# A change to a kernel

A Trainium2 kernel in raw Bass. Each change is traced through the code before it is run; then its result is given, and at the end why.

## The inputs

From the reference program:

~~~python
D_MODEL = 1024
BATCH = 1
SEQ = 512
DEPTH = 2
DEC_BATCH = 1
DEC_SEQ = 64
PAST_LEN = 1024
CHUNK = 64
N_PREV_CHUNKS = 8
N_BAND = N_PREV_CHUNKS + 1
BAND_ROWS = N_PREV_CHUNKS * CHUNK
D_MIX = D_MODEL
HEADS_A = 8
HEAD_DIM_A = 64
WIDTH_A = HEADS_A * HEAD_DIM_A
HEADS_R = 4
HEAD_DIM_R = 128
WIDTH_R = HEADS_R * HEAD_DIM_R
N_PROJ = 3 * WIDTH_A + 4 * WIDTH_R
REL_CLIP = 2 * CHUNK
D_FF = -(-8 * D_MODEL // (3 * 256)) * 256
ROPE_BASE = 10000.0
RMS_EPS = 1e-6
GN_EPS = 1e-5
NEG_INF = -1e30
kernel_name = "hybrid_band_attn_retention_stream_step"
_drawn_inputs = setup_inputs
def setup_inputs(seed: int = 0) -> dict:
    key = jax.random.key(seed)
    ks = jax.random.split(key, 16)
    a_rows = min(BAND_ROWS, PAST_LEN)
    nrm = lambda k, shape, s: jax.random.normal(k, shape, jnp.float32) * s
    return {
        "x_prompt": nrm(ks[0], (BATCH, SEQ, D_MODEL), 1.0),
        "x_sample": nrm(ks[1], (DEC_BATCH, DEC_SEQ, D_MODEL), 1.0),
        "cache_a_k": nrm(ks[2], (DEPTH, DEC_BATCH, a_rows, HEADS_A, HEAD_DIM_A), 1.0),
        "cache_a_v": nrm(ks[3], (DEPTH, DEC_BATCH, a_rows, HEADS_A, HEAD_DIM_A), 1.0),
        "state_ret": nrm(ks[4], (DEPTH, DEC_BATCH, HEADS_R, HEAD_DIM_R, HEAD_DIM_R), 0.5),
        "norm_mix": 1.0 + nrm(ks[5], (DEPTH, D_MODEL), 0.02),
        "w_in": nrm(ks[6], (DEPTH, D_MODEL, N_PROJ), D_MODEL ** -0.5),
        "q_norm": 1.0 + nrm(ks[7], (DEPTH, HEAD_DIM_A), 0.02),
        "k_norm": 1.0 + nrm(ks[8], (DEPTH, HEAD_DIM_A), 0.02),
        "rel_table": nrm(ks[9], (DEPTH, HEADS_A, 2 * REL_CLIP + 1), 0.1),
        "ret_norm": 1.0 + nrm(ks[10], (DEPTH, WIDTH_R), 0.02),
        "w_out": nrm(ks[11], (DEPTH, D_MIX, D_MODEL), D_MIX ** -0.5),
        "norm_ffn": 1.0 + nrm(ks[12], (DEPTH, D_MODEL), 0.02),
        "w_gate": nrm(ks[13], (DEPTH, D_MODEL, D_FF), D_MODEL ** -0.5),
        "w_up": nrm(ks[14], (DEPTH, D_MODEL, D_FF), D_MODEL ** -0.5),
        "w_down": nrm(ks[15], (DEPTH, D_FF, D_MODEL), D_FF ** -0.5),
    }
def setup_inputs(seed=0):
    import zlib
    import numpy as np
    out = dict(_drawn_inputs(seed))
    spreads = {}
    factors = {'q_norm': 8.0,
     'k_norm': 2.693,
     'rel_table': 4.834,
     'ret_norm': 4.476,
     'norm_ffn': 2.759,
     'cache_a_k': 8.0,
     'cache_a_v': 8.0}
    for name, (base, spread) in spreads.items():
        noise = np.random.default_rng([zlib.crc32(name.encode()), seed]).standard_normal(out[name].shape)
        drawn = base * np.exp(spread * noise) if base else spread * noise
        out[name] = __import__('jax').numpy.asarray(drawn.astype(out[name].dtype))
    for name, factor in factors.items():
        out[name] = (out[name] * factor).astype(out[name].dtype)
    return out
~~~

## The kernel

This version passes the check below. Parts that the changes do not touch are left out, as marked.

~~~python
import concourse.bass as bass
from concourse import mybir
from contextlib import ExitStack
F32 = mybir.dt.float32
F32R = mybir.dt.float32r
ALU = mybir.AluOpType
ACT = mybir.ActivationFunctionType
P = 128
DEPTH = 2
D = 1024
KD = D // P
SEQ, DEC = 512, 64
TOK = SEQ + DEC
HALF = TOK // 2
QT = SEQ // P
TT = QT + 1
HA, DA = 8, 64
HR, DR = 4, 128
WA, WR = HA * DA, HR * DR
# ... lines 20 to 23 left out
FT = DFF // P // GROUPS
U_IN = (3 * WA + 4 * WR) // P
U_OUT = D // P
U_LAYER = U_IN + U_OUT + GROUPS * U_OUT
KH = KD // 2
SEVEN = 7
G_PROD = SEVEN * FT
RING = 2
# ... lines 32 to 34 left out
EV = RING + KD
# ... lines 36 to 50 left out
def tok(t):
    return slice(t * P, t * P + rows(t))
# ... lines 53 to 55 left out
    dims = [list(d) for d in ap.ap]
# ... lines 57 to 59 left out
    return bass.AP(tensor=ap.tensor, offset=ap.offset + step * (n - 1), ap=dims)
def build(nc, x_prompt, x_sample, cache_k, cache_v, state_in, norm_mix, w_in, q_norm, k_norm, rel_table,
# ... lines 62 to 64 left out
    with ctx:
        ROW = TOK * 4
        base = (nc.sbuf_base + 31) // 32 * 32
        A_X = base
        A_MIX = A_X + KD * ROW
        A_SH = A_MIX + 2 * KD * ROW
        A_W = A_SH + 2 * KD * ROW + 2 * FT * ROW
        UNIT = FT * P * 4
        A_ATT = A_W + 3 * RING * UNIT
# ... lines 74 to 76 left out
        def place(name, shape, dt, at):
            return nc.alloc_sbuf_tensor_at(name, shape, dt, offset=at)
        nc.alloc_sbuf_tensor("arena", [P, (A_MISC - base) // 4], F32)
        x = place("x", [P, KD, TOK], F32, A_X)
        mix = place("mix", [P, KD, 2, TOK], F32R, A_MIX)
        qk = place("qk", [P, 2 * WA // P, TOK], F32, A_SH)
# ... lines 83 to 87 left out
        vt = place("vt", [P, 4, TOK], F32, A_SH + 12 * ROW)
        qk_ret = place("qk_ret", [P, 8, TOK], F32, A_SH + 16 * ROW)
        A_T = A_SH + 24 * ROW
        va = place("va", [P, TT, WA], F32, A_T)
# ... lines 92 to 117 left out
        assert A_FIRST + 2 * KD * P * 4 <= A_ACT + 2 * FT * ROW
        mix_sq = qk_ret
        next_sq = place("next_sq", [P, KD, TOK], F32, A_SH)
        SLOT = KH * P * 4
        A_HI = A_W + 4 * SLOT
        A_LO = A_HI + 6 * SLOT
        A_RAW2 = A_MIX + 2 * KD * ROW - 4 * SLOT
        assert A_LO + 6 * SLOT <= A_ATT and 3 * KH * 2 * HROW <= 2 * KD * ROW - 4 * SLOT
# ... lines 126 to 131 stand in the diff
        lo_down = [place(f"lo_down{i}", [P, FT, P], F32R, A_LO + DOWN_AT * i) for i in range(RING)]
        pair_raw = [place(f"pair_raw{i}", [P, 2, 2, KH * P], F32, at) for i, at in enumerate((A_W, A_RAW2))]
        first_raw = place("first_raw", [P, 2, 2, KH * P], F32, A_FIRST)
        A_PAIR = A_ATT + 4 * SLOT
        FACTORS = ("S2", "S1", "A11", "A12", "S3", "S4")
        f_hi = {name: place(f"hi_{name}", [P, KH, P], F32R, A_HI + SLOT * i) for i, name in enumerate(FACTORS)}
        f_lo = {name: place(f"lo_{name}", [P, KH, P], F32R, A_LO + SLOT * i) for i, name in enumerate(FACTORS)}
        f_hi["A22"] = place("hi_A22", [P, KH, P], F32R, A_PAIR)
        f_lo["A22"] = place("lo_A22", [P, KH, P], F32R, A_PAIR + SLOT)
        w_sum = {name: place(f"sum_{name}", [P, KH * P], F32, at) for name, at in (
            ("S1", A_STRIP), ("S2", A_STRIP + SLOT), ("S3", A_PAIR + 2 * SLOT), ("S4", A_PAIR + 3 * SLOT))}
# ... lines 143 to 151 left out
        sc = place("sc", [P, RING, 2, SEQ], F32, A_ATT)
        pt = place("pt", [P, RING, 2, SEQ], F32, A_ATT + RING * 2 * SEQ * 4)
        work = place("work", [P, 3, TOK], F32, A_ATT)
        swap = place("swap", [P, TOK], F32, A_ATT + RING * 2 * SEQ * 4)
        p_ret = place("p_ret", [P, RING, TOK], F32, A_ATT)
        qd = place("qd", [P, RING, TOK - P], F32, A_ATT + RING * TOK * 4)
        o_tok = place("o_tok", [P, RING, TT, P], F32, A_ATT + RING * 2 * SEQ * 4)
        s_run = place("s_run", [P, RING, QT - 1, DR], F32, A_ATT + RING * 2 * SEQ * 4 + RING * TT * P * 4)
        assert RING * (2 * TOK - P) <= RING * 2 * SEQ and RING * (TT * P + (QT - 1) * DR) <= RING * 2 * SEQ
        A_PT, W_A = A_ATT + RING * 2 * SEQ * 4, 3 * P
        pt_a = [place(f"pt_a{i}", [P, 2, W_A], F32, at) for i, at in enumerate((A_PT + 2 * W_A * 4, A_LO + 2 * SLOT))]
        pt_b = place("pt_b", [P, 2, W_A], F32, A_PT)
        pt_c = place("pt_c", [P, 2, SEQ], F32, A_HI + 2 * SLOT)
        pt_dec = place("pt_dec", [P, SEQ], F32, A_PT + 4 * W_A * 4)
        pt_own = place("pt_own", [P, P], F32, A_LO + 2 * SLOT + 2 * W_A * 4)
        assert 4 * W_A + SEQ <= 2 * RING * SEQ and 2 * SEQ * 4 <= 2 * SLOT and (2 * W_A + P) * 4 <= 2 * SLOT
        sc_dec = sc.rearrange("p r a b -> p r (a b)")
        strip_odd = place("strip_odd", [P, 2, STRIP], F32, A_STRIP)
        strips = (strip_even, strip_odd)
        att = [place(f"att{p}", [P, 2, TOK], F32R, at) for p, at in enumerate((A_T, A_T + 2 * ROW, A_S2, A_STRIP))]
        assert 2 * 2 * ROW <= TT * WA * 4 and 2 * ROW <= RING * STRIP * 4
# ... lines 173 to 178 left out
        inv = sb("inv", [P, TT])
# ... lines 180 to 188 left out
        ps = ctx.enter_context(nc.psum_tensor("ps", [P, 8, 512], F32))
        def sem(name):
            return ctx.enter_context(nc.semaphore(name))
        raw_loaded = [sem(f"raw_loaded{s}") for s in range(RING)]
        hi_done, lo_done, w_used, evacuated = sem("hi_done"), sem("lo_done"), sem("w_used"), sem("evacuated")
# ... lines 194 to 199 left out
        h_hi, h_lo, sq_done, sq_sum = sem("h_hi"), sem("h_lo"), sem("sq_done"), sem("sq_sum")
        half_ps, half_out = sem("half_ps"), sem("half_out")
        rms_stat, rms_root, rms_inv, rms_bcast, rms_row = (sem(n) for n in (
# ... lines 203 to 205 left out
        qk_stat, qk_root, qk_inv, qk_hi, qk_lo, qk_bcast, qk_normed = (sem(n) for n in (
            "qk_stat", "qk_root", "qk_inv", "qk_hi", "qk_lo", "qk_bcast", "qk_normed"))
        ret_ready, tok_ps, tok_evac, g_silu = (sem(n) for n in ("ret_ready", "tok_ps", "tok_evac", "g_silu"))
# ... lines 209 to 216 left out
        qbd_zero, qbd_ready, spread_in_sb, spread_set = sem("qbd_zero"), sem("qbd_ready"), sem("spread_in_sb"), sem("spread_set")
# ... lines 218 to 233 left out
        passed = {e.engine: sem(f"passed_{i}") for i, e in enumerate((nc.gpsimd, nc.scalar, nc.vector, nc.tensor, nc.sync))}
        y_ps, y_out = sem("y_ps"), sem("y_out")
        y_copied = [sem(f"y_copied{i}") for i in range(2)]
        y_last = sem("y_last")
        att_moved = sem("att_moved")
        rows_set = sem("rows_set")
        last_ps, last_x, qk_gains_in = sem("last_ps"), sem("last_x"), sem("qk_gains_in")
        y_rest_ps, y_rest_copied = sem("y_rest_ps"), sem("y_rest_copied")
        mix_gains_in, mix_gains_ps, mix_gains_set, rest_set, x_sample_in, x_head = (sem(n) for n in (
            "mix_gains_in", "mix_gains_ps", "mix_gains_set", "rest_set", "x_sample_in", "x_head"))
        x_rest_in = [sem(f"x_rest_in{s}") for s in range(1, KD // 2)]
        block = ctx.enter_context(nc.Block())
        ident = cst[:, C_ID:C_ID + P]
        cos, sin = cst[:, C_COS:C_COS + SEQ], cst[:, C_SIN:C_SIN + SEQ]
        def dense(s):
            return ps[:, 2 * s:2 * s + 2, 0:HALF]
        def halves(ap):
            return ap.rearrange("p (a b) -> p a b", a=2)
        def head_rows(h):
            return slice(DA * (h % 2), DA * (h % 2) + DA)
        def x_count(l, which):
            return U_LAYER * l + (RING if which == 0 else U_IN + EV)
        def wait_apart(eng, *waits):
            for semaphore, count in waits:
                eng.wait_ge(semaphore, count)
            eng.sem_inc(passed[eng.engine], 1)
# ... lines 260 to 265 stand in the diff
        OPERAND.update({name: (sums_b, i) for i, name in enumerate(("T2", "T3", "T4"))})
        FIRST_PAIRS = (("A11", "S1", "A12", "S2", "S4", "S3"), ("A11", "S1", "S2", "A12", "S4", "S3"))
        STEPS = ("A11", "A22", "S2", "S1", "A12", "S3", "S4")
        FACTOR_OF = {"A11": "B11", "A12": "B21", "A22": "T4", "S1": "T1", "S2": "T2", "S3": "T3", "S4": "B22"}
        class Pair:
            def __init__(self, i, off, g):
# ... lines 272 to 296 left out
        ITEMS_A = [(p, tiles) for p in range(PAIRS) for tiles in TILES_A]
        NA = len(ITEMS_A)
        STEPS_A = NA + 2
        FIRST_HALF = 3 * WA // P
# ... lines 301 to 304 left out
        assert FIRST_R == 2 * (UNITS_H - HR)
        NORM_ORDER = [j + 4 * i for j in range(4) for i in range(2)]
        def probs_home(p, tiles):
            return {0: pt_a[p % 2], 2: pt_b, 3: pt_c, QT: pt_dec}[tiles[0]]
        def ahead(k):
            return k % IA == 1 and IA < k < NA
        def opening(k):
            return ahead(k + 1)
        def score_bank(k):
            return 6 if ahead(k) else 2
        def keys_of(tiles):
# ... lines 316 to 322 stand in the diff
            return i % 2 if i < FIRST_R else 6 + i % 2
        def prompt_rows(ap, n):
            dims = [list(d) for d in ap.ap]
            return bass.AP(tensor=ap.tensor, offset=ap.offset, ap=[dims[0], [0, n]] + dims[1:])
        SPARE = HALF
        CUT = 3 * P
# ... lines 329 to 332 left out
        def ret_tok(t):
            return tok(t) if t < QT else LATE
        def tok_rows(group, t):
            return P if group == 2 else rows(t)
        @block.sync
        def _(sp):
            sp.dma_start(cst[:, C_ID:C_ID + P], const[:, C_ID:C_ID + P]).then_inc(ident_in, 16)
            def load(slot, n, src, dst, also=0):
                sp.wait_ge(hi_done, n + 1 + also)
                sp.wait_ge(lo_done, n + 1 + also)
                sp.dma_start(dst[slot][:], src).then_inc(raw_loaded[slot], 16)
            def load_in(l, c, s, also=0):
                load(s, U_LAYER * l + c + s,
                     w_in[l].rearrange("(k p) n -> p k n", p=P)[:, :, bass.ds((c + s) * P, P)], raw_of, also)
            for s in range(KD // 2):
                c = slice(2 * P * s, 2 * P * s + 2 * P)
                sp.dma_start(stage[:, 0:QT, c], x_prompt[0].rearrange("(t p) d -> p t d", p=P)[:, :, c]).then_inc(x_in[s], 16)
                if s == 0:
                    load_in(0, 0, 0, also=1)
                if s:
                    sp.dma_start(stage[0:DEC, QT, c], x_sample[0][:, c]).then_inc(x_rest_in[s - 1], 16)
            for l in range(DEPTH):
# ... lines 355 to 361 stand in the diff
                sp.wait_ge(tok_evac, 3 * TT * l + TT)
                sp.dma_start(nv_prompt[l, 0].rearrange("(t p) h d -> p t (h d)", p=P), va[:, 0:QT, :]).then_inc(va_out, 16)
                sp.dma_start(nv_sample[l, 0].rearrange("p h d -> p (h d)"), va[0:DEC, QT, :]).then_inc(va_out, 16)
                with sp.Fori(VALUES_AT // 2, U_IN // 2) as c2:
                    c = 2 * c2
                    for s in range(2):
                        load_in(l, c, s)
                def load_out(c, s):
                    load(s, U_LAYER * l + FIRST_OUT + c + s,
                         w_out[l].rearrange("(k p) n -> p k n", p=P)[:, :, bass.ds((c + s) * P, P)], raw_of)
# ... lines 372 to 374 left out
                wait_apart(sp, (evacuated, U_LAYER * l + U_IN + EV + 1))
                wait_apart(sp, (att_moved, 16 * PAIRS * (l + 1)))
# ... lines 377 to 383 left out
                for g in range(GROUPS):
# ... lines 385 to 392 left out
                    def load_next(n):
                        old = n.prev().prev()
                        wait_apart(sp, (f_lo_done, made + n.prev().at("A22") + 1))
                        wait_apart(sp, (w_summed, summed + old.count(4, 4)))
                        for i, w in enumerate((w_gate, w_up)):
                            load_pair(n, i, w)
                    if g:
                        wait_apart(sp, (lo_done, before + U_OUT))
                        for i, w in enumerate((w_gate, w_up)):
                            load_pair(Pair(0, 0, g), i, w)
                    if g == 0:
                        wait_apart(sp, (w_used, before + U_OUT))
                    else:
                        wait_apart(sp, (lo_done, before + U_OUT - 1))
# ... lines 407 to 421 left out
                    for s in range(2):
                        wait_apart(sp, (f_lo_done, made + (LAST.at("A22") if s == 0 else G_PROD - 1) + 1))
                        wait_apart(sp, (w_summed, summed + 4 * (FT - 1 + s)))
# ... lines 425 to 429 left out
            for c in range(KD - 1):
                cols = slice(P * c, P * c + P)
                sp.wait_ge(y_copied[0], c + 1)
                sp.dma_start(y_tok[:, :, cols], stage[:, 0:QT, cols]).then_inc(y_out, 16)
                sp.wait_ge(y_copied[1], c + 1)
                sp.dma_start(y_sample[0][:, cols], stage[0:DEC, QT, cols]).then_inc(y_out, 16)
            cols = slice(P * KD - P, P * KD)
            sp.wait_ge(y_copied[0], KD)
            sp.dma_start(y_tok[:, 2:QT, cols], stage[:, 2:QT, cols]).then_inc(y_out, 16)
            sp.wait_ge(y_copied[1], KD)
            sp.dma_start(y_sample[0][:, cols], stage[0:DEC, QT, cols]).then_inc(y_out, 16)
            sp.wait_ge(y_last, 1)
            sp.dma_start(y_prompt[0][0:P, cols], stage[:, 0, cols]).then_inc(y_out, 16)
            sp.wait_ge(y_out, 16 * (2 * KD + 2))
            sp.wait_ge(ka_out, 32 * DEPTH)
            sp.wait_ge(va_out, 32 * DEPTH)
            for s in range(RING):
                sp.wait_ge(st_stored[s], 2 * 16 * HR // RING * DEPTH)
        @block.gpsimd
        def _(pool):
            pool.dma_start(work[0:DEPTH * HA, 2, 0:2 * REL + 1], rel_table.rearrange("l h r -> (l h) r")).then_inc(rel_in, 16)
            at = DEPTH * (KD + WR // P)
            for src in (q_norm, k_norm):
                for half in range(2):
                    pool.dma_start(gain_rows[at:at + DEPTH, DA * half:DA * half + DA], src).then_inc(qk_gains_in, 16)
# ... lines 455 to 460 left out
            for l in range(DEPTH):
# ... lines 462 to 481 left out
                wait_apart(pool, (w_used, U_LAYER * l + RING + 1))
# ... lines 483 to 489 left out
                wait_apart(pool, (qk_normed, 8 * l + 8))
# ... lines 491 to 495 left out
                wait_apart(pool, (tok_evac, 3 * TT * l + 2 * TT))
# ... lines 497 to 504 left out
                for h in range(HR):
                    if h == HR - 1:
                        wait_apart(pool, (w_used, U_LAYER * l + U_IN + RING))
                        wait_apart(pool, (ot_lo, PAIRS * l + PAIRS))
                        for p in range(PAIRS):
                            pool.dma_start(mix[:, p, :, :], att[p][:]).then_inc(att_moved, 16)
# ... lines 511 to 514 left out
        def _(eng):
            def hi(slot, count, n, dst, src):
                eng.wait_ge(raw_loaded[slot], count)
                eng.wait_ge(w_used, n + 1)
                nc.scalar.activation(dst[slot][:], src[slot][:], ACT.Copy).then_inc(hi_done, 1)
            def norm_in(l, which, dst, k):
                eng.wait_ge(evacuated, x_count(l, which) + k + 1)
                nc.scalar.activation(dst[:, k, 0, :], x[:, k, :], ACT.Copy,
                                     scale=gain[:, which * KD + k:which * KD + k + 1]).then_inc(h_hi, 1)
            def square_in(l, which, sq, k):
                eng.wait_ge(evacuated, x_count(l, which) + k + 1)
# ... lines 526 to 532 left out
            def tok_copy(l, group, dst, t):
                eng.wait_ge(tok_ps, 3 * TT * l + TT * group + tok_order(group).index(t) + 1)
                r = tok_rows(group, t)
                nc.scalar.activation(dst[0:r, t, :], ps[0:r, tok_bank(group, t), :], ACT.Copy).then_inc(tok_evac, 1)
# ... lines 537 to 546 left out
            for k in range(KD):
                eng.wait_ge(x_ps, k + 1)
                nc.scalar.activation(x[:, k, HEAD:TOK], ps[:, 5 + 2 * (k % 2), 0:TOK - HEAD], ACT.Copy).then_inc(x_tail, 1)
# ... lines 550 to 558 left out
            for l in range(DEPTH):
# ... lines 560 to 564 left out
                for n in range(8):
                    if n >= 3:
                        unit_hi(n + 1)
                    eng.wait_ge(evacuated, U_LAYER * l + n + EV + 1)
                    nc.scalar.activation(mix_sq[:, n, :], qk[:, n, :], ACT.Square).then_inc(sq_done, 1)
# ... lines 570 to 573 left out
                nc.scalar.activation(qk_root_col[:, 0:SEQ], ps[:, 6, :], ACT.Sqrt, scale=1.0 / DA,
                                     bias=cst[:, C_EPS:C_EPS + 1])
                nc.scalar.activation(qk_root_col[:, SEQ:TOK], ps[:, 7, 0:DEC], ACT.Sqrt, scale=1.0 / DA,
                                     bias=cst[:, C_EPS:C_EPS + 1]).then_inc(qk_root, 1)
                unit_hi(11)
                unit_hi(12)
                eng.wait_ge(spread_in_sb, 16 * l + 16)
                nc.scalar.activation(spread_r[:], spread[:], ACT.Copy).then_inc(spread_set, 1)
                eng.wait_ge(qk_inv, l + 1)
                nc.scalar.activation(qk_hi_row[:], qk_col, ACT.Copy).then_inc(qk_hi, 1)
# ... lines 584 to 595 stand in the diff
                def attn_out(p):
                    eng.wait_ge(pv_done, NA * l + IA * (p + 1))
                    nc.scalar.activation(q_rev[:, p, 0:SEQ].rearrange("p (t q) -> p t q", t=QT),
                                         backwards(ps[:, 6, :].rearrange("p (t q) -> p t q", t=QT), P), ACT.Copy)
                    nc.scalar.activation(q_rev[:, p, SEQ:TOK], backwards(ps[:, 7, 0:DEC], DEC), ACT.Copy).then_inc(ot_out, 1)
                def probs_out(k):
                    p, tiles = ITEMS_A[k]
                    eng.wait_ge(pt_ps, NA * l + k + 1)
                    homes = 2 if tiles[0] == 0 else 1
                    if p >= homes:
                        eng.wait_ge(pv_done, NA * l + IA * (p - homes + 1))
                    home = probs_home(p, tiles)
                    if tiles[0] < QT:
                        w = keys_of(tiles)[-1][1].stop
                        nc.scalar.activation(home[:, :, 0:w], ps[:, 4:6, 0:w], ACT.Copy).then_inc(pt_out, 1)
                    else:
                        nc.scalar.activation(home[:], ps[:, 4, :], ACT.Copy)
                        nc.scalar.activation(pt_own[0:DEC, :], ps[0:DEC, 5, 0:P], ACT.Copy).then_inc(pt_out, 1)
                def exponentials(k):
                    p, tiles = ITEMS_A[k]
# ... lines 616 to 645 left out
                def attn_hi(p):
                    eng.wait_ge(ot_out, HA // 2 * l + p + 1)
                    nc.scalar.activation(att[p][:, 0, :], q_rev[:, p, :], ACT.Copy).then_inc(ot_hi, 1)
                def ret_keys(h):
# ... lines 650 to 653 left out
                    nc.scalar.activation(kd_tok[:, h % 2, 0:QT, :], ps[:, 0, :].rearrange("p (t n) -> p t n", t=QT), ACT.Copy,
                                         scale=cst[:, c:c + 1])
                    nc.scalar.activation(kd_tok[:, h % 2, QT, :], ps[:, 1, 0:P], ACT.Copy,
                                         scale=cst[:, c + HR:c + HR + 1]).then_inc(kd_evac, 1)
                def group_normalise(h):
# ... lines 659 to 661 left out
                    for t in range(TT):
                        last = nc.scalar.activation(o_tok[:, h % 2, t, :], ret_tile(t), ACT.Identity,
                                                    scale=gni[:, t:t + 1], bias=gnb[:, t:t + 1])
# ... lines 665 to 670 left out
                def gate_silu_of(h):
                    eng.wait_ge(evacuated, U_LAYER * l + U_IN - HR + h + EV + 1)
                    nc.scalar.activation(gate[:, h, :], gate[:, h, :], ACT.Silu).then_inc(g_silu, 1)
                def ret_hi(h):
                    eng.wait_ge(w_used, U_LAYER * l + U_IN + RING)
                    eng.wait_ge(or_done, HR * l + h + 1)
                    nc.scalar.activation(mix[:, 4 + h, 0, :], gate[:, h, :], ACT.Copy).then_inc(or_hi, 1)
# ... lines 678 to 706 left out
                def operand_last_hi():
                    c = KD - 1
                    eng.wait_ge(gains_set, 1)
                    eng.wait_ge(evacuated, x_count(l, 1) + c + 1)
                    nc.scalar.activation(sums_a[:, 1:3, c - KH, 0, :], halves(x[:, c, :]), ACT.Copy,
                                         scale=gain[:, KD + c:KD + c + 1]).then_inc(b_hi, 1)
                def operand_last():
                    c = KD - 1
                    eng.wait_ge(gains_set, 1)
                    eng.wait_ge(evacuated, x_count(l, 1) + c + 1)
                    eng.wait_ge(b_lo, (KD + 4) * l + c - 1)
                    nc.scalar.activation(h_f[:, h_row(c), :], x[:, c, :], ACT.Copy, scale=gain[:, KD + c:KD + c + 1]).then_inc(h_set, 1)
# ... lines 719 to 726 left out
                def square_late(c):
                    eng.wait_ge(evacuated, x_count(l, 1) + c + 1)
# ... lines 729 to 731 left out
                def rms_rows(l):
                    eng.wait_ge(rms_bcast, 2 * l + 2)
                    nc.scalar.activation(row_f[:, 0:SEQ], ps[:, 7, :], ACT.Copy)
                    nc.scalar.activation(row_f[:, SEQ:TOK], ps[:, 6, P:P + DEC], ACT.Copy).then_inc(rms_row, 1)
                def sum_hi(t, some, count):
                    eng.wait_ge(t_set, 2 * KH * l + count)
                    nc.scalar.activation(sums_b[:, t, some, 0, :], t_f[:, 1 + t, some, :], ACT.Copy).then_inc(b_hi, 1)
                def factor_hi(g, n, name, free=None):
# ... lines 740 to 747 left out
                    nc.scalar.activation(f_hi[name].rearrange("p k n -> p (k n)"), src, ACT.Copy).then_inc(f_hi_done, 1)
# ... lines 749 to 753 left out
                for c in range(U_OUT):
# ... lines 755 to 758 left out
                    if c == U_OUT - 1:
                        eng.wait_ge(w_used, U_LAYER * l + FIRST_DOWN + RING)
# ... lines 761 to 767 left out
                for g in range(GROUPS):
# ... lines 769 to 771 left out
                    def product_1(n):
# ... lines 773 to 775 left out
                        nc.scalar.activation(p1_f[:, n.par, :], ps[:, BANK_1, 0:HALF], ACT.Copy).then_inc(p1_out, 1)
                    def corner_11(n):
# ... lines 778 to 780 left out
                        nc.scalar.activation(work[:, 0, 0:HALF], ps[:, BANK_1, 0:HALF], ACT.Copy).then_inc(c11_out, 1)
# ... lines 782 to 784 left out
                    def act_high(n):
                        wait_apart(eng, (act_f, nth + n.count(1, 1)))
                        nc.scalar.activation(act[:, bass.ds(n.count(1, 0), 1), 0, :].rearrange("p a b -> p (a b)"), work[:, 2, :],
                                             ACT.Copy).then_inc(act_hi, 1)
# ... lines 789 to 847 left out
                    def y_copy(c):
                        b, cols = 4 + 2 * (c % 2), slice(P * c, P * c + P)
                        eng.wait_ge(y_ps, c + 1)
                        nc.scalar.activation(stage[:, 0:QT, cols], ps[:, b, :].rearrange("p (t n) -> p t n", t=QT),
                                             ACT.Copy).then_inc(y_copied[0], 1)
                        nc.scalar.activation(stage[0:DEC, QT, cols], ps[0:DEC, b + 1, 0:P], ACT.Copy).then_inc(y_copied[1], 1)
# ... lines 854 to 867 left out
                    else:
                        cols = slice(P * KD - P, P * KD)
                        eng.wait_ge(y_rest_ps, 1)
                        nc.scalar.activation(stage[:, 0:2, cols], ps[:, 1, 0:2 * P].rearrange("p (t n) -> p t n", t=2),
                                             ACT.Copy).then_inc(y_rest_copied, 1)
                        eng.wait_ge(y_ps, KD)
                        nc.scalar.activation(stage[:, 2:QT, cols], ps[:, 6, 0:2 * P].rearrange("p (t n) -> p t n", t=2),
                                             ACT.Copy).then_inc(y_copied[0], 1)
                        nc.scalar.activation(stage[0:DEC, QT, cols], ps[0:DEC, 7, 0:P], ACT.Copy).then_inc(y_copied[1], 1)
# ... lines 877 to 879 left out
        def _(dve):
            def lo(slot, n, dst, src, high):
                dve.wait_ge(hi_done, n + RING + 1)
                nc.vector.tensor_tensor(dst[slot][:], src[slot][:], high[slot][:].bitcast(F32), ALU.subtract).then_inc(lo_done, 1)
            def projected(n):
                dve.wait_ge(w_used, n + RING + 1)
            def scaled(n, s, dst):
                projected(n)
                nc.vector.tensor_tensor(halves(dst), dense(s), halves(row_f[:]), ALU.mult).then_inc(evacuated, 1)
            def norm_lo(l, which, dst, k):
                dve.wait_ge(h_hi, KD * l + k + 1)
                nc.vector.scalar_tensor_tensor(dst[:, k, 1, :], x[:, k, :], gain[:, which * KD + k:which * KD + k + 1],
                                               dst[:, k, 0, :].bitcast(F32), ALU.mult, ALU.subtract).then_inc(h_lo, 1)
            def add_square(l, which, sq, k):
# ... lines 894 to 896 left out
                nc.vector.tensor_tensor(sq[:, 0, :], sq[:, 0, :], sq[:, k, :], ALU.add).then_inc(sq_sum, 1)
            def rms_invert(l, which):
                dve.wait_ge(rms_root, 2 * l + which + 1)
                nc.vector.reciprocal(inv[:, 0:QT], root[:, 0:QT])
                nc.vector.reciprocal(inv[0:DEC, QT:TT], root[0:DEC, QT:TT]).then_inc(rms_inv, 1)
# ... lines 902 to 906 left out
            dve.sem_inc(lo_done, RING)
            dve.sem_inc(evacuated, RING)
            nc.vector.memset(row_f[:], 0.0).then_inc(warm_set, 1)
            nc.vector.memset(inv[:], 0.0).then_inc(rows_set, 1)
# ... lines 911 to 914 left out
            def x_copy(k):
                dve.wait_ge(x_head, k + 1)
                nc.vector.tensor_copy(x[:, k, 0:HEAD], ps[:, 4 + 2 * (k % 2), 0:HEAD]).then_inc(evacuated, 1)
# ... lines 918 to 949 left out
            for l in range(DEPTH):
# ... lines 951 to 956 left out
                for n in range(2):
                    scaled(U_LAYER * l + n, n % 2, qk[:, n, :])
                projected(U_LAYER * l + 2)
                nc.vector.tensor_tensor(halves(qk[:, 2, :]), ps[:, 4:6, 0:HALF], halves(row_f[:]), ALU.mult).then_inc(evacuated, 1)
# ... lines 961 to 965 left out
                if l == 0:
                    bias_lines()
                for n in range(3, 12):
                    unit_lo(n + 1)
                    if n == 8:
                        dve.wait_ge(qk_stat, l + 1)
# ... lines 972 to 984 stand in the diff
                    bank = ps[:, half_bank(i), 0:HALF]
                    if half == 0:
                        dve.wait_ge(half_ps, UNITS_H * l + n - FIRST_HALF + 1)
                    else:
                        projected(U_LAYER * l + n)
                    out = evacuated if half else half_out
                    if n < FIRST_HALF + 8:
# ... lines 992 to 994 left out
                        nc.vector.tensor_tensor(dst, bank, rcos[:, c], ALU.mult)
                        swapped = swap[:, c] if i < PRE else vt[:, 0, c]
                        nc.vector.tensor_tensor(swapped[0:H, :], bank[H:P, :], rsin[H:P, c], ALU.mult)
                        nc.vector.tensor_tensor(swapped[H:P, :], bank[0:H, :], rsin[0:H, c], ALU.mult).then_inc(out, 1)
                        dve.wait_ge(*(out, U_LAYER * l + n + EV + 1) if half else (out, UNITS_H * l + n - FIRST_HALF + 1))
                        nc.vector.tensor_tensor(dst, dst, swapped, ALU.add).then_inc(ret_ready, 1)
                    else:
# ... lines 1002 to 1005 left out
                        nc.vector.tensor_tensor(dst, bank, row_f[:, c], ALU.mult).then_inc(out, 1)
                    if half == 0 and i >= PRE and low:
                        unit_lo(n + 1)
                def qk_normalise(i):
# ... lines 1010 to 1012 left out
                    if j < 4:
                        in_pairs = "p (h t q) -> p h t q"
                        tiles = q_rev[:, j, 0:SEQ].rearrange(in_pairs, h=2, q=P)
# ... lines 1016 to 1023 left out
                    last.then_inc(qk_normed, 1)
# ... lines 1025 to 1038 left out
                dve.wait_ge(tok_ps, 3 * TT * l + TT)
                def decode_queries(p):
                    if p == 0:
                        dve.wait_ge(qbd_zero, l + 1)
                        dve.wait_ge(qk_normed, 8 * l + 8)
# ... lines 1044 to 1047 left out
                def add_bias(k):
                    p, tiles = ITEMS_A[k]
# ... lines 1050 to 1070 left out
                def scale_probs(k):
                    p, tiles = ITEMS_A[k]
# ... lines 1073 to 1154 left out
                def gated_lo(h):
                    dve.wait_ge(or_hi, HR * l + h + 1)
                    nc.vector.tensor_tensor(mix[:, 4 + h, 1, :], gate[:, h, :], mix[:, 4 + h, 0, :].bitcast(F32), ALU.subtract).then_inc(or_lo, 1)
                def states(h):
                    H = P // 2
                    dve.wait_ge(dec_st_ps, HR * l + h + 1)
                    nc.vector.scalar_tensor_tensor(st_tmp[:, 1, :], s_in[:, h, :], float(gamma(h) ** DEC), ps[:, 6, SPARE:SPARE + DR],
                                                   ALU.mult, ALU.add).then_inc(st_sum, 1)
# ... lines 1163 to 1203 left out
                def add_to_x(n, s, c):
                    projected(n)
                    xc = x[:, bass.ds(c, 1), :].rearrange("p o (a b) -> p (o a) b", a=2)
                    nc.vector.tensor_tensor(xc, dense(s), xc, ALU.add).then_inc(evacuated, 1)
                PARTS = KD + 4
                def operand(c):
                    dve.wait_ge(evacuated, x_count(l, 1) + c + 1)
# ... lines 1211 to 1301 left out
                for g in range(GROUPS):
# ... lines 1303 to 1457 left out
                    def add_last_parts():
                        c, late, early = U_OUT - 1, slice(2 * P, TOK), slice(0, 2 * P)
                        dve.wait_ge(last_ps, 1)
                        dve.wait_ge(evacuated, U_LAYER * l + (FIRST_DOWN + U_OUT * g + c) + EV)
                        nc.vector.tensor_tensor(work[:, 1, late], ps[:, 2, 0:TOK - 2 * P], row_f[:, late], ALU.mult).then_inc(down_scaled, 1)
                        wait_apart(dve, (down_scaled, group_no(l, g) * U_OUT + c + 1))
                        nc.vector.tensor_tensor(x[:, c, late], work[:, 1, late], x[:, c, late], ALU.add).then_inc(last_x, 1)
# ... lines 1465 to 1469 left out
                        nc.vector.tensor_tensor(stage[:, 0:2, cols], ps[:, 4, 0:2 * P].rearrange("p (t n) -> p t n", t=2),
                                                stage[:, 0:2, cols], ALU.add).then_inc(y_last, 1)
# ... lines 1472 to 1487 left out
        def _(pe):
            PASSES = ((0, 0), (0, 1), (1, 0))
# ... lines 1490 to 1503 left out
            def unit(n, slot, nk, src, ready=None, bank=None, midway=None):
                pe.wait_ge(lo_done, n + RING + 1)
                if bank is None:
                    pe.wait_ge(evacuated, n + EV - 1)
                    bank = 2 * slot
# ... lines 1509 to 1518 left out
                last.then_inc(w_used, 1)
# ... lines 1520 to 1526 left out
            def rms_spread(l, which):
                pe.wait_ge(rms_inv, 2 * l + which + 1)
# ... lines 1529 to 1532 left out
            def to_tokens(l, group, tiles, some=range(TT)):
                for t in some:
                    before = [u for u in range(t) if tok_bank(group, u) == tok_bank(group, t)]
                    if before:
                        wait_apart(pe, (tok_evac, 3 * TT * l + TT * group + before[-1] + 1))
                    cols = ret_tok(t) if group == 2 else tok(t)
                    for j in range(4):
                        last = nc.tensor.transpose(ps[0:tok_rows(group, t), tok_bank(group, t), P * j:P * j + P], tiles[:, j, cols], ident)
                    last.then_inc(tok_ps, 1)
            pe.sem_inc(w_used, RING)
# ... lines 1543 to 1552 left out
            def x_tiles(k):
# ... lines 1554 to 1558 left out
                if k >= 2:
                    pe.wait_ge(evacuated, RING + k - 1)
# ... lines 1561 to 1576 left out
            pe.wait_ge(lo_done, RING + 1)
            for k in range(KD):
                pe.wait_ge(h_lo, k + 1)
# ... lines 1580 to 1582 left out
            last.then_inc(w_used, 1)
# ... lines 1584 to 1588 left out
            for l in range(DEPTH):
                def in_unit(n, slot, ready=None):
                    unit(U_LAYER * l + n, slot, KD, mix, ready)
                def mix_ready(k):
                    pe.wait_ge(h_lo, KD * l + k + 1)
                def in_units(a, b):
                    with pe.Fori(a // 2, b // 2) as n2:
                        n = 2 * n2
                        for s in range(2):
                            in_unit(n + s, s)
                if l:
                    in_unit(0, 0, mix_ready)
                in_unit(1, 1)
                rms_sums(l, 0, next_sq if l else mix_sq)
# ... lines 1603 to 1609 stand in the diff
                    for i in range(2):
                        for c in range(4):
                            out = ps[SELW * c:SELW * c + SELW, 6, :] if part.stop == SEQ else ps[SELW * c:SELW * c + SELW, 7, 0:DEC]
# ... lines 1613 to 1629 stand in the diff
                            last = nc.tensor.matmul(ps[:, half_bank(i), 0:HALF], weights(w, n % 2, KD)[:, k, :],
                                                    mix[:, k, part, HALF * half:HALF * half + HALF],
                                                    start=k == 0 and j == 0, stop=k == KD - 1 and j == 2)
                    last.then_inc(w_used if half else half_ps, 1)
                def spread_roots(i):
                    j, b = NORM_ORDER[i], 4 + 2 * (i % 2)
                    if i >= 2:
                        pe.wait_ge(qk_normed, 8 * l + i - 1)
                    w, cut = spread_r[:, P * j:P * j + P], 2 * P if j < 4 else HALF
                    nc.tensor.matmul(ps[:, b, 0:cut], w, qk_part[:, 0:cut], start=True, stop=True)
                    last = nc.tensor.matmul(ps[:, b + 1, 0:TOK - cut], w, qk_part[:, cut:TOK], start=True, stop=True)
                    last.then_inc(qk_bcast, 1)
                for i in range(PRE):
# ... lines 1643 to 1655 stand in the diff
                        spread_roots(2 * i - 1)
                def cache_keys(p):
                    pe.wait_ge(kc_loaded, 16 * PAIRS * l + 16 * (p + 1))
                    if p:
                        pe.wait_ge(s_ps, NA * l + IA * p)
                        pe.wait_ge(ot_out, PAIRS * l + p)
# ... lines 1662 to 1664 left out
                def scores(k):
                    p, tiles = ITEMS_A[k]
                    keys = qk[:, 4 + p, :]
# ... lines 1668 to 1688 left out
                def probs(k):
                    p, tiles = ITEMS_A[k]
# ... lines 1691 to 1703 left out
                def values(k):
                    p, tiles = ITEMS_A[k]
# ... lines 1706 to 1731 left out
                pe.wait_ge(evacuated, U_LAYER * l + FIRST_HALF + EV)
                pe.wait_ge(qk_normed, 8 * l + 2)
                for k in range(STEPS_A):
# ... lines 1735 to 1737 left out
                    if k == 1:
                        pe.wait_ge(tok_evac, 3 * TT * l + TT + 1)
# ... lines 1740 to 1746 left out
                    if k == 0:
                        pe.wait_ge(qk_normed, 8 * l + 8)
                        pe.wait_ge(evacuated, U_LAYER * l + FIRST_HALF + (PRE - 1) // 2 + EV + 1)
                        to_tokens(l, 1, qk[:, 4:8, :], tok_order(1))
                    if k == 1:
                        pe.wait_ge(tok_evac, 3 * TT * l + 2 * TT)
# ... lines 1753 to 1768 left out
                def ret_scores(h):
                    if h:
                        pe.wait_ge(decayed, HR * l + h)
                        pe.wait_ge(evacuated, U_LAYER * l + U_IN - HR + h + EV)
# ... lines 1773 to 1809 left out
                pe.wait_ge(evacuated, U_LAYER * l + U_IN - HR + EV)
# ... lines 1811 to 1818 left out
                for h in range(HR):
# ... lines 1820 to 1823 left out
                    else:
                        pe.wait_ge(tok_evac, 3 * TT * l + 3 * TT - 1)
                    half_unit(FIRST_R + 2 * h)
                    if h == 0:
                        pe.wait_ge(tok_evac, 3 * TT * l + 3 * TT)
# ... lines 1829 to 1840 left out
                pe.wait_ge(evacuated, U_LAYER * l + U_IN + EV)
                pe.wait_ge(lo_done, U_LAYER * l + FIRST_OUT + RING + 1)
# ... lines 1843 to 1847 left out
                pe.wait_ge(lo_done, U_LAYER * l + FIRST_OUT + RING + 2)
# ... lines 1849 to 1851 left out
                passes(6, 0, KD - 1, KD, mix).then_inc(w_used, 1)
                for k in range(KH, KD):
                    last = passes(2, 1, k, KD, mix)
                last.then_inc(w_used, 1)
# ... lines 1856 to 1863 left out
                for g in range(GROUPS):
# ... lines 1865 to 1868 left out
                    def product(n, name, index, bank, start, *waits):
# ... lines 1870 to 1879 left out
                    def first_product(name, bank, start, *waits):
# ... lines 1881 to 1900 left out
                    def steps(n, after_first=False):
                        old, bank = n.prev(), BANK_6[n.par]
# ... lines 1903 to 1977 left out
def tables():
    import numpy as np
    half = DR // 2
    inv = (np.float32(10000.0) ** (-np.arange(half, dtype=np.float32) / np.float32(half))).astype(np.float32)
# ... lines 1982 to 1988 left out
    scale = DR ** -0.5
# ... lines 1990 to 2032 left out
~~~

## The check

Each version is built for the chip and then run in the instruction-level simulator with its race detector on. The run must end, and the outputs must be finite and agree with the reference within bounds. A version can fail by a data race, a semaphore race, a deadlock, NaN or inf, wrong values, a read of memory that it has not written, or a refusal by the build. The simulator fills memory that was never written with NaN and refuses most reads of bytes that still belong to an earlier tile.

## Change 1, to the kernel above

~~~diff
--- before.py
+++ after.py
@@ -126,6 +126,9 @@
         raw_of = [place(f"raw_of{i}", [P, KD, P], F32, A_W + 2 * SLOT * i) for i in range(RING)]
         hi_of = [place(f"hi_of{i}", [P, KD, P], F32R, A_HI + 4 * SLOT * i) for i in range(RING)]
         lo_of = [place(f"lo_of{i}", [P, KD, P], F32R, A_LO + 4 * SLOT * i) for i in range(RING)]
+        raw_val = [place(f"raw_val{i}", [P, 2, WA], F32, A_W + 2 * SLOT * i) for i in range(RING)]
+        hi_val = [place(f"hi_val{i}", [P, 2, WA], F32R, A_HI + 4 * SLOT * i) for i in range(RING)]
+        lo_val = [place(f"lo_val{i}", [P, 2, WA], F32R, A_LO + 4 * SLOT * i) for i in range(RING)]
         DOWN_AT = 6 * SLOT - UNIT
         raw_down = [place(f"raw_down{i}", [P, FT, P], F32, at) for i, at in enumerate((A_RAW2, A_W))]
         hi_down = [place(f"hi_down{i}", [P, FT, P], F32R, A_HI + DOWN_AT * i) for i in range(RING)]
@@ -260,6 +263,8 @@
         FIRST_COLS = 2 * P
         FIRST_OUT = U_IN
         VALUES_AT = 3 * WA // P + 8
+        FIRST_VAL = 2 * WA // P
+        VAL_UNITS = WA // P
         FIRST_DOWN = U_IN + U_OUT
         BANK_1, BANK_5, BANK_6 = 4, 5, (3, 0)
         OPERAND = {name: (sums_a, i) for i, name in enumerate(("B11", "B21", "B22", "T1"))}
@@ -316,7 +321,7 @@
             at = [sum(P * (u + 1) for u in tiles[0:i]) for i in range(len(tiles) + 1)]
             return [(t, slice(at[i], at[i + 1])) for i, t in enumerate(tiles)]
         def tok_bank(group, t):
-            return (4 + t % 4, (4, 5, 6, 7, 1)[t], (4, 5, 3, 6, 4)[t])[group]
+            return ((4, 5, 2, 3, 1)[t], (4, 5, 6, 7, 1)[t], (4, 5, 3, 6, 4)[t])[group]
         def tok_order(group):
             return (QT,) + tuple(range(QT)) if group == 1 else tuple(range(TT))
         def half_bank(i):
@@ -355,7 +360,14 @@
                 if l:
                     load_in(l, 0, 0, also=1)
                 load_in(l, 0, 1)
-                with sp.Fori(1, VALUES_AT // 2) as c2:
+                with sp.Fori(1, FIRST_VAL // 2) as c2:
+                    c = 2 * c2
+                    for s in range(2):
+                        load_in(l, c, s)
+                for j in range(VAL_UNITS):
+                    load(j % 2, U_LAYER * l + FIRST_VAL + j,
+                         w_in[l].rearrange("(k p) n -> p k n", p=P)[:, 2 * j:2 * j + 2, 2 * WA:3 * WA], raw_val)
+                with sp.Fori((FIRST_VAL + VAL_UNITS) // 2, VALUES_AT // 2) as c2:
                     c = 2 * c2
                     for s in range(2):
                         load_in(l, c, s)
@@ -584,12 +596,15 @@
                 def half_unit(i):
                     if i % 2 == 0:
                         unit_hi(FIRST_HALF + i // 2 + 1)
+                eng.wait_ge(spread_set, l + 1)
+                eng.wait_ge(rms_inv, 2 * l + 1)
+                for t in range(QT):
+                    eng.wait_ge(tok_ps, 3 * TT * l + t + 1)
+                    nc.scalar.activation(va[:, t, :], ps[:, tok_bank(0, t), :], ACT.Copy, scale=inv[:, t:t + 1]).then_inc(tok_evac, 1)
+                eng.wait_ge(tok_ps, 3 * TT * l + TT)
+                nc.scalar.activation(va[0:DEC, QT, :], vt[0:DEC, 3, 0:WA], ACT.Copy, scale=inv[0:DEC, QT:TT]).then_inc(tok_evac, 1)
                 for i in range(PRE):
                     half_unit(i)
-                    if i == 1:
-                        eng.wait_ge(spread_set, l + 1)
-                        for t in range(TT):
-                            tok_copy(l, 0, va, t)
                 def cache_keys(p):
                     eng.wait_ge(kct_ps, HA // 2 * l + p + 1)
                     nc.scalar.activation(kc_t[:], ps[:, 7, :], ACT.Copy).then_inc(kct_evac, 1)
@@ -972,13 +987,19 @@
                     if n == 10:
                         dve.wait_ge(qk_root, l + 1)
                         nc.vector.reciprocal(qk_col, qk_root_col).then_inc(qk_inv, 1)
-                    scaled(U_LAYER * l + n, n % 2, qk[:, n, :] if n < 8 else vt[:, n - 8, :])
+                    if n < FIRST_VAL:
+                        scaled(U_LAYER * l + n, n % 2, qk[:, n, :])
                 dve.wait_ge(qk_hi, l + 1)
                 nc.vector.tensor_scalar(qk_masked_row, qk_hi_row[:].bitcast(F32), cst[:, C_MASK + 1:C_MASK + 2], None,
                                         ALU.mult).then_inc(qk_masked, 1)
                 dve.wait_ge(qk_masked, l + 1)
                 nc.vector.scalar_tensor_tensor(qk_part[:], qk_col, cst[:, C_MASK:C_MASK + 1], qk_masked_row,
                                                ALU.mult, ALU.add).then_inc(qk_lo, 1)
+                projected(U_LAYER * l + FIRST_VAL + VAL_UNITS - 1)
+                low_part, bank = vt[0:DEC, 3, 0:WA], ps[:, tok_bank(0, QT), :]
+                nc.vector.tensor_copy(low_part, bank[DEC:P, :]).then_inc(evacuated, VAL_UNITS)
+                dve.wait_ge(evacuated, U_LAYER * l + FIRST_VAL + VAL_UNITS + EV)
+                nc.vector.tensor_tensor(low_part, low_part, bank[0:DEC, :], ALU.add).then_inc(tok_ps, 1)
                 def half_unit(i, low=True):
                     n, half = FIRST_HALF + i // 2, i % 2
                     c = slice(HALF * half, HALF * half + HALF)
@@ -1603,7 +1624,28 @@
                 unit(U_LAYER * l + 2, 0, KD, mix, bank=4, midway=lambda: rms_spread(l, 0))
                 in_unit(3, 1)
                 in_units(4, 8)
-                in_unit(8, 0)
+                def value_unit(j):
+                    n, slot = FIRST_VAL + j, j % 2
+                    pe.wait_ge(lo_done, U_LAYER * l + n + RING + 1)
+                    if j == 0:
+                        pe.wait_ge(evacuated, U_LAYER * l + n - 2 + EV + 1)
+                    for kk in range(2):
+                        k = 2 * j + kk
+                        for t in range(QT):
+                            if k == 0 and tok_bank(0, t) == 2:
+                                pe.wait_ge(evacuated, U_LAYER * l + n - 1 + EV + 1)
+                            for i, (w, part) in enumerate(PASSES):
+                                last = nc.tensor.matmul(ps[:, tok_bank(0, t), :], mix[:, k, part, tok(t)], (hi_val, lo_val)[w][slot][:, kk, :],
+                                                        start=k == 0 and i == 0, stop=k == KD - 1 and i == 2)
+                            if k == KD - 1:
+                                last.then_inc(tok_ps, 1)
+                        bank = tok_bank(0, QT)
+                        nc.tensor.matmul(ps[:, bank, :], mix[:, k, :, SEQ:TOK], hi_val[slot][:, kk, :],
+                                         start=k == 0, stop=k == KD - 1, skip_group_check=True)
+                        last = nc.tensor.matmul(ps[0:DEC, bank, :], mix[:, k, 0, SEQ:TOK], lo_val[slot][:, kk, :],
+                                                start=False, stop=k == KD - 1, skip_group_check=True)
+                    last.then_inc(w_used, 1)
+                value_unit(0)
                 pe.wait_ge(const_in, 16)
                 pe.wait_ge(sq_done, 3 * KD * l + 2 * KD)
                 for part in (slice(0, SEQ), slice(SEQ, TOK)):
@@ -1613,17 +1655,17 @@
                             last = nc.tensor.matmul(out, cst[:, C_SEL + SELW * i:C_SEL + SELW * i + SELW],
                                                     mix_sq[:, c + 4 * i, part], start=i == 0, stop=i == 1)
                 last.then_inc(qk_stat, 1)
-                in_unit(9, 1)
-                in_units(10, 12)
+                for j in range(1, VAL_UNITS):
+                    value_unit(j)
                 def half_unit(i):
                     n, half = FIRST_HALF + i // 2, i % 2
                     if half == 0:
                         pe.wait_ge(lo_done, U_LAYER * l + n + RING + 1)
-                    if i < 2:
-                        pe.wait_ge(evacuated, U_LAYER * l + n - 2 + EV + 1)
-                    elif half == 0:
+                    if i == 1:
+                        pe.wait_ge(tok_ps, 3 * TT * l + TT)
+                    elif i and half == 0:
                         pe.wait_ge(half_out, UNITS_H * l + n - FIRST_HALF)
-                    else:
+                    elif i:
                         pe.wait_ge(evacuated, U_LAYER * l + n - 1 + EV + 1)
                     for k in range(KD):
                         for j, (w, part) in enumerate(PASSES):
@@ -1643,13 +1685,10 @@
                     half_unit(i)
                     if i == 0:
                         pe.wait_ge(qk_lo, l + 1)
+                        pe.wait_ge(tok_evac, 3 * TT * l + 2)
                         spread_roots(0)
                         spread_roots(1)
-                    elif i == 1:
-                        pe.wait_ge(evacuated, U_LAYER * l + 11 + EV + 1)
-                        pe.wait_ge(qk_normed, 8 * l + 2)
-                        to_tokens(l, 0, vt)
-                    elif i <= 4:
+                    elif 2 <= i <= 4:
                         if i == 2:
                             pe.wait_ge(tok_evac, 3 * TT * l + TT)
                         spread_roots(2 * i - 2)
~~~

### Trace

1. Hunks, in order.
   - Adds `raw_val`/`hi_val`/`lo_val`, [P, 2, 512], at the addresses of `raw_of`/`hi_of`/`lo_of`.
   - Adds `FIRST_VAL` = 1024//128 = 8 and `VAL_UNITS` = 4.
   - Moves `tok_bank` group 0 to banks 4, 5, 2, 3, 1.
   - Sync: units 2 to 7 load as before, 8 to 11 load as row pairs of the V columns, and 12 to 19 load as before.
   - Scalar: evacuates V for tokens into `va` with `scale=inv`, ahead of `half_unit(0)`.
   - Vector: no scaling for units 8 to 11. It adds a fold of bank 1 into `vt[0:DEC, 3, 0:WA]`, touching `evacuated` (+4) and `tok_ps` (+1).
   - Tensor: adds `value_unit`, changes the waits in `half_unit`, drops the V transposes, and adds a `tok_evac` wait before `spread_roots`.

2. Sizes and weights. `[P, 2, WA]` is 1024 words, the same as `[P, KD, P]`, so each new name covers exactly its old slot. `load` for j = 0 fetches K tiles 0 and 1, columns 1024 to 1535; j = 3 fetches tiles 6 and 7. `value_unit(j)` uses `k = 2 * j + kk`, so `hi_val[slot][:, kk, :]` partition p is feature row 128k+p, matching `mix[:, k, ...]`. The splits are elementwise over the slot, so writing through `raw_of` names or `raw_val` names gives the same bytes. The bodies of `unit_hi` and `unit_lo` are left out.

3. Load counts. Units 2..7 come from `Fori(1, 4)`, 8..11 from the Python loop, and 12..19 from `Fori(6, 10)`. There is no gap or repeat. Each makes one +16 on `raw_loaded[n % 2]`, as before. The slot waits are still n+1.

4. Arithmetic of prompt tiles. For t = 0..3 the stationary operand is `mix[:, k, part, tok(t)]` (M = 128) and the moving one is 512 columns, giving one bank. Start is set at k = 0, i = 0 only, each t in its own bank. Three passes: hi·hi, lo·hi, hi·lo. The four groups stay open together across `qk_stat` matmuls, which write banks 6 and 7. The Trainium skill's PSUM page says `first_mm` clears only its own bank, so no group is disturbed.

5. Decode tile. Stationary `mix[:, k, :, SEQ:TOK]` is [P, 2, 64], so M = 128: rows 0..63 are hi·hi and rows 64..127 are lo·hi. Then `ps[0:DEC, bank, :]` with `start=False` adds hi·lo. Its bits were set by the preceding matmul in the same quadrants, so it accumulates at k = 0 too. The fold copies rows 64..127 to `low_part` and adds rows 0..63: the three products in full. Is the partition shift legal? The fold starts at partitions 64 and 0, both quadrant starts, and the add has one PSUM and one SBUF input, which suits VectorE.

6. Scaling. The old factor was `row_f`, the spread form of `inv`. The new one is `inv[:, t:t + 1]`, partition p being token 128t+p. Written by `rms_invert` with `rms_inv`; the Scalar queue waits `rms_inv >= 2l+1`. The next writer of `inv` is `rms_invert(l, 1)`, behind `rms_root`, which comes from the Scalar queue much later. `inv[0:DEC, QT:TT]` is written for those rows.

7. Banks on entry. Unit 6 used 0/1, unit 7 used 2/3, unit 2 used 4/5. `value_unit(0)`, n = 8, waits `evacuated >= 6+EV+1`, which frees 0, 1, 4, 5. At k = 0, t = 2 it waits for `7+EV+1` before bank 2; bank 3 follows. Bank 1 is written last and is covered.

8. Could the pipeline stall? Vector trip n = 7 makes lo(8) and evacuates unit 7, so `value_unit(0)` ends. Trip 8 makes lo(9), then waits `qk_stat`; Tensor issues that after `value_unit(0)`, needing squares 0..7 only. hi(11) needs unit 9 used, and unit 9 needs lo(9), already made. hi(12) needs unit 10 used, which needs lo(10) from trip 9. `value_unit(3)` needs lo(11) from trip 10. Scalar then reaches `qk_hi` after `qk_inv`; Vector issues `qk_lo`, then `projected(11)`. No cycle appears.

9. `evacuated`. After unit 7 it stands at EV+8. The copy adds 4, giving EV+12, equal to the wait `FIRST_VAL + VAL_UNITS + EV` and to the old count after unit 11. Unit 12 therefore still ends at EV+13. An increment of 4 on a compute instruction is unusual: the skill overview lists compute increments as 1. The printed evidence has `sem_inc(..., RING)` and DMA increments of 16 through the same call, so amounts above 1 exist; whether the builder objects on a compute instruction is not shown.

10. `tok_ps` now has two incrementing engines. Tensor gives 1..4 at k = 7, then `w_used`; Vector increments only after `projected(11)`, so its increment is strictly fifth. Tensor's next one, in `to_tokens` group 1, follows `half_unit(1)` with `pe.wait_ge(tok_ps, 3 * TT * l + TT)`. Every value has a single possible source.

11. Banks on exit. `half_unit(0)` has no bank wait: bank 0 was freed by unit 6, per step 7. `half_unit(1)` writes bank 1 after `tok_ps` reaches 5, when both Vector reads are complete. `spread_roots(0)` writes 4/5 after `tok_evac` 2, when Scalar has read t = 0, 1; `spread_roots(1)` writes 6/7, whose statistics were read before `qk_root`, itself before `qk_lo`. Banks 2/3 are held until `tok_evac` TT at i = 2. `half_unit(2)` waits `half_out` 1, `half_unit(3)` waits unit 12 evacuated: banks 0 and 1 respectively.

12. Does Scalar wait on something behind Tensor's new `tok_evac` wait? Its first two copies need `tok_ps` 1 and 2, `spread_set` and `rms_inv`, all earlier. The fifth needs the Vector fold, which precedes Vector's half units. `unit_hi(13)` now follows the copies, and half units 0 and 1 need only unit 12. The chain drains.

13. `vt` hazards. Later Vector waits `tok_ps` TT, formerly proof that the V reader had finished; now the reader is Scalar's fifth copy. Who rewrites plane 3? The retention V units (from unit 20), each behind `half_ps` or `w_used`, which Tensor issues after the i = 2 wait on `tok_evac` TT. That orders the rewrite after the copy. The scratch at `vt[:, 0, c]` is another plane. Planes 0..2 are no longer written by V, and the one printed V reader, `to_tokens(l, 0, vt)`, is gone.

14. Removed `qk_normed >= 8l+2` guarded transposes into 4..7. The remaining users, `spread_roots(2)` and `(3)`, wait `qk_normed` 1 and 2 by themselves. Under `elif 2 <= i <= 4`, i = 1 falls to nothing, since no later branch is printed.

15. `va` is written somewhat earlier than before. Its store is still behind `tok_evac` 5. Layer 1 writes follow layer 0's feed-forward work through Tensor's value units; the wait on `va_out` for the reuse of this region is left out.

16. Weighing. Counts, banks and data agree on all schedules traced. The riskiest new access is the `half_unit(1)` write of bank 1 after Vector's fold, closed by `pe.wait_ge(tok_ps, 3 * TT * l + TT)`. The residual doubt is a builder objection to the increment of 4 or to the three-dimensional stationary operand; neither is shown. The forecast is that this version will pass.

Verdict before the run: it passes the check (chance of passing: 82 in 100).

### Result

The version was refused by the build.

~~~text
AssertionError: matmul: the stationary operand (lhsT) lowers to [[9216, 128], [576, 2], [1, 64]], which must be a [K, M] pattern with exactly one free dimension (got 3 dims including the partition dim); slice or rearrange lhsT so its free dims merge (the compiler back end: "RHS AP can only have one free dimension")
  line 2069, in kernel: build(nc, *aps, lines)
  line 1508, in build: @block.tensor
  line 1648, in _: value_unit(0)
  line 1643, in value_unit: nc.tensor.matmul(ps[:, bank, :], mix[:, k, :, SEQ:TOK], hi_val[slot][:, kk, :],
~~~

## Trying a fix

The message names the decode matmul in `value_unit`. Its stationary operand, `mix[:, k, :, SEQ:TOK]`, lowers to `[[9216, 128], [576, 2], [1, 64]]`: 2 halves stepping `TOK` = 576, each with 64 adjacent tokens. They would merge only with a step of 64, so two free dimensions remain where one is allowed. Steps 5 and 16 of the trace took this shape for M = 128 and only doubted it. The change introduced the line; the prompt tiles fix `part` and are legal. A repair must select one part per matmul. Writing the second part at partition 64 would keep the packing, but adds an F32R matmul at a new column position. Running all three `PASSES` into `ps[0:DEC, bank, :]` uses the row range of the existing low-weight matmul. Rows 64 to 127 then stay unwritten, so Vector's fold must become one copy of rows 0 to 63, still supplying `tok_ps` 1 and `evacuated` 4.

~~~diff
--- before.py
+++ after.py
@@ -998,7 +998,7 @@
                 projected(U_LAYER * l + FIRST_VAL + VAL_UNITS - 1)
                 low_part, bank = vt[0:DEC, 3, 0:WA], ps[:, tok_bank(0, QT), :]
-                nc.vector.tensor_copy(low_part, bank[DEC:P, :]).then_inc(evacuated, VAL_UNITS)
-                dve.wait_ge(evacuated, U_LAYER * l + FIRST_VAL + VAL_UNITS + EV)
-                nc.vector.tensor_tensor(low_part, low_part, bank[0:DEC, :], ALU.add).then_inc(tok_ps, 1)
+                nc.vector.tensor_copy(low_part, bank[0:DEC, :]).then_inc(tok_ps, 1)
+                dve.wait_ge(tok_ps, 3 * TT * l + TT)
+                dve.sem_inc(evacuated, VAL_UNITS)
                 def half_unit(i, low=True):
                     n, half = FIRST_HALF + i // 2, i % 2
@@ -1641,8 +1641,7 @@
                                 last.then_inc(tok_ps, 1)
                         bank = tok_bank(0, QT)
-                        nc.tensor.matmul(ps[:, bank, :], mix[:, k, :, SEQ:TOK], hi_val[slot][:, kk, :],
-                                         start=k == 0, stop=k == KD - 1, skip_group_check=True)
-                        last = nc.tensor.matmul(ps[0:DEC, bank, :], mix[:, k, 0, SEQ:TOK], lo_val[slot][:, kk, :],
-                                                start=False, stop=k == KD - 1, skip_group_check=True)
+                        for i, (w, part) in enumerate(PASSES):
+                            last = nc.tensor.matmul(ps[0:DEC, bank, :], mix[:, k, part, SEQ:TOK], (hi_val, lo_val)[w][slot][:, kk, :],
+                                                    start=k == 0 and i == 0, stop=k == KD - 1 and i == 2)
                     last.then_inc(w_used, 1)
                 value_unit(0)
~~~

Every new stationary operand has one free dimension, and the three products accumulate in one group of bank 1, opened at k = 0. The copy raises `tok_ps` to 5 and the following `sem_inc` brings `evacuated` to EV + 12, so both totals stand, without an increment of 4 on a compute instruction. The build stopped before any simulation, so a hidden fault in the earlier `va` writes or in left-out waits is the main risk. A pass is somewhat more likely than not. Chance of passing: 66 in 100.

The patched version read memory that it had not written, or went out of bounds.

~~~text
RuntimeError: Attempt to read data for sbuf tensor raw_of0_80 (id: 38) accessed memory that's potentially conflicting with
  - raw_val0_86 (line 78, 
~~~

### A second try, on top of the first

The run shows that the first cause was right and its patch held: the version now builds, and the simulator meets a second fault that the build refusal hid. The message says that a read of `raw_of0` touched bytes conflicting with `raw_val0`; the rest of its list is cut. The change placed `raw_val` over `raw_of`, and `load` fills it for units 8 to 11. The splits, whose bodies are left out, likely still read `raw_of`, so the bytes belong to a tensor that they do not name. Step 2 took equal bytes as enough. The same slip stands in `hi_val` and `lo_val`: the splits likely write `hi_of` and `lo_of`, while `value_unit` reads the other names. All three must be views of the existing tensors. Retyping the shared splits would need left-out lines.

~~~diff
--- before.py
+++ after.py
@@ -127,7 +127,5 @@
         hi_of = [place(f"hi_of{i}", [P, KD, P], F32R, A_HI + 4 * SLOT * i) for i in range(RING)]
         lo_of = [place(f"lo_of{i}", [P, KD, P], F32R, A_LO + 4 * SLOT * i) for i in range(RING)]
-        raw_val = [place(f"raw_val{i}", [P, 2, WA], F32, A_W + 2 * SLOT * i) for i in range(RING)]
-        hi_val = [place(f"hi_val{i}", [P, 2, WA], F32R, A_HI + 4 * SLOT * i) for i in range(RING)]
-        lo_val = [place(f"lo_val{i}", [P, 2, WA], F32R, A_LO + 4 * SLOT * i) for i in range(RING)]
+        raw_val, hi_val, lo_val = ([w.rearrange("p (a b) n -> p a (b n)", a=2) for w in ring] for ring in (raw_of, hi_of, lo_of))
         DOWN_AT = 6 * SLOT - UNIT
         raw_down = [place(f"raw_down{i}", [P, FT, P], F32, at) for i, at in enumerate((A_RAW2, A_W))]
@@ -346,5 +344,5 @@
                 sp.wait_ge(hi_done, n + 1 + also)
                 sp.wait_ge(lo_done, n + 1 + also)
-                sp.dma_start(dst[slot][:], src).then_inc(raw_loaded[slot], 16)
+                sp.dma_start(dst[slot][:, :, :], src).then_inc(raw_loaded[slot], 16)
             def load_in(l, c, s, also=0):
                 load(s, U_LAYER * l + c + s,
~~~

Each view splits the 8 planes of 128 columns into 2 rows of 512, the same bytes in the same order, so load, splits and matmuls share one tensor per slot and the ownership conflict goes. The full index in `load` serves tensors and views alike. No count or address moves. The run stopped at an early read, so the new waits, the fold and the earlier `va` writes are still untested; they traced clean, which leaves a pass more likely than not. Chance of passing: 70 in 100.

The patched version passed the check.

The pass confirms both patches together; the patched version was not run on a chip. It cures both faults for the check: one part per operand, and one tensor per weight slot over the same bytes. It gives up the M = 128 packing and the fold, so each K tile takes three decode matmuls instead of two. "A repair must select one part per matmul" is too strong: two parts copied side by side would also merge. "All three must be views of the existing tensors" is too strong as well: splits that named the new tensors for units 8 to 11 would also agree. The readers in the left-out splits were a guess. The second patch moves no address, byte or count, so the program does the same as after the first patch, and only the check's objection to the names is gone.

## Why change 1 failed

The rule, which the message supplies, is that a stationary operand is a [K, M] pattern with exactly one free dimension. Before the change the printed projection matmuls were protected by their roles: `mix` was the moving operand, and `weights(w, n % 2, KD)[:, k, :]`, one run of 128 columns, was stationary. `value_unit` swapped the roles.

The second rule is in the check: most reads are refused when their bytes still belong to an earlier tile. The simulator judges this by the placed tensor, so for most reads bytes last written through one tensor may not be read through another, even where address and size agree. Before the change `load_in` filled `raw_of` for all the projection units; the bodies of the splits and of `weights` are left out. A view of the placed tensor keeps one owner.

On a chip. The build refuses this version, so no program exists and nothing reaches a chip.

The trace in hindsight. Step 5 wrote the failing shape down, "Stationary `mix[:, k, :, SEQ:TOK]` is [P, 2, 64], so M = 128", and multiplied 2 by 64 as if the dims merged. It then asked "Is the partition shift legal?" about the fold, not about the matmul operand. The one-free-dim rule first appears in the message, but the printed stationary operand `cst[:, C_SEL + SELW * i:C_SEL + SELW * i + SELW]` has one free dim, and this one stood out. Step 16 named "the three-dimensional stationary operand" as a doubt and set it aside as not shown.

Step 2 missed the second fault. It concluded that writing through either set of names "gives the same bytes", which is true of the addresses, but it did not ask which tensor each reader names.

The first patch replaced the subject of the other doubt of steps 9 and 16, the increment of 4 on a compute instruction, with `dve.sem_inc(evacuated, VAL_UNITS)`. The bank and count orders of steps 7, 8, 10 and 12 stand in the patched version, which passed.

To carry over. When a change gives matmul a new stationary slice, write its [step, count] pairs from the tensor's declared shape and check that the free dims merge into one; a contiguous partial slice, of more than one element, of the last dim under a kept outer dim of more than one element does not. When it places a new tensor over an old one, check that every reader names the tensor through which the bytes were last written, or use a view.
